# A change to a kernel

A Trainium2 kernel in raw Bass. Each change is traced through the code before it is run; then its result is given, and at the end why.

## The inputs

From the reference program:

~~~python
D_MODEL = 2048
BATCH = 1
SEQ = 512
DEPTH = 1
N_MIXERS = 4
N_HEADS = 16
HEAD_DIM = D_MODEL // N_HEADS
MLA_HEADS = 16
MLA_Q_LORA = 512
MLA_KV_LORA = 512
MLA_NOPE = 128
MLA_ROPE = 64
MLA_V = 128
ROPE_THETA = 10000.0
HGRN_EXPAND = 128
HGRN_HEADS = D_MODEL // HGRN_EXPAND
HGRN_KDIM = HGRN_EXPAND
HGRN_VDIM = D_MODEL // HGRN_HEADS
HGRN_CHUNK = 64
Q_BLOCK = 128
MOBA_BLOCK = 256
MOBA_TOPK = 3
MOBA_Q_CHUNK = 16
D_FF = 4 * D_MODEL
ALPHA = float((2 * DEPTH) ** 0.25)
BETA = float((8 * DEPTH) ** -0.25)
LN_EPS = 1e-5
RMS_EPS = 1e-6
N_MLA_LAYERS = len(range(0, DEPTH, N_MIXERS))
N_HGRN_LAYERS = len(range(1, DEPTH, N_MIXERS))
N_SB_LAYERS = len(range(2, DEPTH, N_MIXERS))
N_MOBA_LAYERS = len(range(3, DEPTH, N_MIXERS))
kernel_name = "hybrid_mla_hgrn2_stickbreak_moba_deepnorm"
F32 = jnp.float32
_drawn_inputs = setup_inputs
def setup_inputs(seed: int = 0) -> dict:
    key = jax.random.key(seed)
    ks = jax.random.split(key, 20)
    def dense(k, shape, fan_in, scale=1.0):
        return jax.random.normal(k, shape, F32) * (scale * fan_in ** -0.5)
    def gain(k, shape):
        return 1.0 + 0.05 * jax.random.normal(k, shape, F32)
    D = D_MODEL
    mla_in_w = MLA_Q_LORA + MLA_KV_LORA + MLA_ROPE
    return {
        "x": jax.random.normal(ks[0], (BATCH, SEQ, D), F32),
        "mla_w_in": dense(ks[1], (N_MLA_LAYERS, D, mla_in_w), D),
        "mla_q_norm": gain(ks[2], (N_MLA_LAYERS, MLA_Q_LORA)),
        "mla_kv_norm": gain(ks[3], (N_MLA_LAYERS, MLA_KV_LORA)),
        "mla_w_uq": dense(ks[4], (N_MLA_LAYERS, MLA_Q_LORA, MLA_HEADS * (MLA_NOPE + MLA_ROPE)), MLA_Q_LORA),
        "mla_w_ukv": dense(ks[5], (N_MLA_LAYERS, MLA_KV_LORA, MLA_HEADS * (MLA_NOPE + MLA_V)), MLA_KV_LORA),
        "mla_w_o": dense(ks[6], (N_MLA_LAYERS, MLA_HEADS * MLA_V, D), MLA_HEADS * MLA_V, BETA),
        "hgrn_w_in": dense(ks[7], (N_HGRN_LAYERS, D, 4 * D), D),
        "hgrn_lb_logits": 0.1 * jax.random.normal(ks[8], (DEPTH, D), F32),
        "hgrn_o_norm": gain(ks[9], (N_HGRN_LAYERS, D)),
        "hgrn_w_o": dense(ks[10], (N_HGRN_LAYERS, D, D), D, BETA),
        "sb_w_in": dense(ks[11], (N_SB_LAYERS, D, 3 * D), D),
        "sb_w_o": dense(ks[12], (N_SB_LAYERS, D, D), D, BETA),
        "moba_w_in": dense(ks[13], (N_MOBA_LAYERS, D, 3 * D), D),
        "moba_w_o": dense(ks[14], (N_MOBA_LAYERS, D, D), D, BETA),
        "ln_g": gain(ks[15], (DEPTH, 2, D)),
        "ln_b": 0.02 * jax.random.normal(ks[16], (DEPTH, 2, D), F32),
        "mlp_w1": dense(ks[17], (DEPTH, D, D_FF), D),
        "mlp_w2": dense(ks[18], (DEPTH, D_FF, D), D_FF, BETA),
    }
def setup_inputs(seed=0):
    import zlib
    import numpy as np
    out = dict(_drawn_inputs(seed))
    spreads = {}
    factors = {'mla_q_norm': 8.0, 'mla_kv_norm': 8.0}
    for name, (base, spread) in spreads.items():
        noise = np.random.default_rng([zlib.crc32(name.encode()), seed]).standard_normal(out[name].shape)
        drawn = base * np.exp(spread * noise) if base else spread * noise
        out[name] = __import__('jax').numpy.asarray(drawn.astype(out[name].dtype))
    for name, factor in factors.items():
        out[name] = (out[name] * factor).astype(out[name].dtype)
    return out
~~~

## The kernel

This version passes the check below. Parts that the changes do not touch are left out, as marked.

~~~python
import concourse.bass as bass
from concourse import mybir
from contextlib import ExitStack
P = 128
D = 2048
S = 512
KD = D // P
TT = S // P
LORA = 512
KL = LORA // P
HEADS = 16
PAIRS = HEADS // 2
# ... lines 13 to 25 left out
O_HB = CG * KD // 2
# ... lines 27 to 38 left out
HT = S // 2
HK = KD // 2
# ... lines 41 to 56 left out
KB = 1024
# ... lines 58 to 62 left out
                ("A21", B11, 2), ("A21", B12, 3), ("A22", B21, 2), ("A22", B22, 3)),
               (("A11", B11, 0), ("A21", B11, 2), ("A11", B12, 1), ("A21", B12, 3),
                ("A12", B21, 0), ("A22", B21, 2), ("A12", B22, 1), ("A22", B22, 3)))
def up_parts(i, u):
    return STEPS * i + (4 - STEPS) * PLAIN + u + 1
def up_steps(i, u):
    return STEPS * i + (PLAIN_STEPS - STEPS) * PLAIN + u + 1
def step_at(q, pos):
    return LAST_ORDER[pos] if q == PERIODS - 1 else pos
def mla_mlp_program(nc, xT, x, w, w_up, w_down, const, gain, ln, out):
    f32, f32r = mybir.dt.float32, mybir.dt.float32r
    ALU, ACT, AX = mybir.AluOpType, mybir.ActivationFunctionType, mybir.AxisListType
    with ExitStack() as ctx:
        arena = ctx.enter_context(nc.sbuf_tensor("arena", [P, 53200], f32))
        base = nc.sbuf_base - 53200 * 4
        place = [base]
        def sb(name, shape, dt=f32, at=None):
            size = 4
            for n in shape[1:]:
                size *= n
            if at is None:
                at = place[0]
                place[0] += size
            assert at + size <= base + 53200 * 4, name
            return nc.alloc_sbuf_tensor_at(name, shape, dt, offset=at)
        def sem(name):
            return ctx.enter_context(nc.semaphore(name))
        act_hi, act_lo = sb("act_hi", [P, KD, S], f32r), sb("act_lo", [P, KD, S], f32r)
        mid_hi, mid_lo = sb("mid_hi", [P, 8, S], f32r), sb("mid_lo", [P, 8, S], f32r)
        overlay = place[0]
        assert overlay == base + 96 * KB
        probs = sb("probs", [P, 2, SCORE_COLS])
        pt_hi = sb("pt_hi", [P, 2, SCORE_COLS], f32r)
# ... lines 96 to 103 stand in the diff
        rope_cos, rope_sin = rope_table[:, 0:S], rope_table[:, S:2 * S]
        assert place[0] <= base + 164 * KB
        q_hi, q_lo = act_hi[:, HEADS - 2:HEADS, :], act_lo[:, HEADS - 2:HEADS, :]
        x_raw = sb("x_raw", [P, KD, S], at=load_area)
        latent = sb("latent", [P, 2 * KL, S], at=overlay)
        square = sb("square", [P, KL, S], at=overlay + 4 * 2 * KL * S)
        diag = sb("diag", [P, TT, P], at=overlay + 4 * 3 * KL * S)
        raw = sb("raw", [P, RAWS, HB], at=base + 164 * KB)
        place[0] = base + 172 * KB
        w_hi, w_lo = sb("w_hi", [P, SLOTS, HB], f32r), sb("w_lo", [P, SLOTS, HB], f32r)
        table = sb("table", [P, 2 * P])
        ident = table[:, 0:P]
        mask = table[:, P:2 * P]
        ident_r, mask_r = sb("ident_r", [P, P], f32r), sb("mask_r", [P, P], f32r)
        ones = sb("ones", [P, P])
        gains = sb("gains", [P, 8 + 2 * KD])
        small = sb("small", [P, 160])
        ssq, root, inv, tmp, rstd = (small[:, 4 * i:4 * i + 4] for i in range(5))
        all_roots = (ssq, root, inv, tmp, rstd)
        nmr = small[:, 20:24]
        moments = small[:, 24:32].rearrange("p (t m) -> p t m", m=2)
        row_max = small[:, 32:40].rearrange("p (h t) -> p h t", h=2)
        neg_max = small[:, 40:48].rearrange("p (h t) -> p h t", h=2)
        row_sum = small[:, 48:56].rearrange("p (h t) -> p h t", h=2)
        inv_sum = small[:, 56:64].rearrange("p (h t) -> p h t", h=2)
        stats = small[:, 64:160].rearrange("p (t c s) -> p t c s", t=TT, c=CG)
        rows = sb("rows", [P, TT, D], at=base + 80 * KB)
        up_act = [None] * STEPS
        for step, left in enumerate(STEP_OF):
            up_act[left] = tuple(sb(f"up_{part}{left}", [P, HK, HT], f32r, at=base + (UP_ACT_AT[step] + 8 * i) * KB)
                                 for i, part in enumerate(("hi", "lo")))
        a21 = up_act[S3]
        norm_t = sb("norm_t", [P, KD, 2, HT], at=base + 112 * KB)
        sum_1 = sb("sum_1", [P, HK, HT], at=base + 80 * KB)
        sum_2 = sb("sum_2", [P, HK, HT], at=base + 88 * KB)
        b12, t3, b22_0, b11_0, b21_0, b22_1 = (sb(f"up_{name}", [P, HB], at=base + (148 + 4 * i) * KB)
                                               for i, name in enumerate(("b12", "t3", "b22_0", "b11_0", "b21_0", "b22_1")))
        b11_1, b21_1 = (sb(f"up_{name}_1", [P, HB], at=base + (134 + 4 * i) * KB) for i, name in enumerate(("b11", "b21")))
        b11, b21, b22 = (b11_0, b11_1), (b21_0, b21_1), (b22_0, b22_1)
        hidden = sb("hidden", [P, 8, HT], at=base + 112 * KB)
        h_hi, h_lo = (sb(f"h_{part}", [P, STEPS, HT], f32r, at=base + (120 + 7 * i) * KB)
                      for i, part in enumerate(("hi", "lo")))
        kept = sb("kept", [P, 3, HT], at=base + 144 * KB)
        acc = sb("acc", [P, TT, D], at=base + 80 * KB)
        down_act = [sb(f"down_act{s}", [P, 2, CK, HT], f32r, at=base + DOWN_ACT_AT[s] * KB) for s in range(STEPS)]
        residual = sb("residual", [P, 2, D // 2], at=base + 112 * KB)
        ln_rows = sb("ln_rows", [P, 2, D], at=base)
        d_b12, d_b11, d_b22_0 = (sb(f"d_{name}", [P, 2, HB], at=base + (148 + 8 * i) * KB)
                                 for i, name in enumerate(("b12", "b11", "b22_0")))
        d_b21 = sb("d_b21", [P, 2, HB], at=base + 134 * KB)
        d_t3, d_b22_1 = sb("d_t3", [P, 2, HB], at=base + 56 * KB), sb("d_b22_1", [P, 2, HB], at=base + 120 * KB)
        d_b22 = (d_b22_0, d_b22_1)
        rows_kept = nc.dram_tensor("rows_kept", (TT, P, D), f32).ap()
        acts_kept = nc.dram_tensor("acts_kept", (DOWN_CHUNKS, STEPS, P, 2, CK, HT), f32).ap()
        bank = ctx.enter_context(nc.psum_tensor("bank", [P, 8, 512], f32))
        def score_bank(h):
            return bank[:, 3 * h:3 * h + 3, :].rearrange("p b n -> p (b n)")
        x_loaded = [sem(f"x_loaded{i}") for i in range(KD // 2)]
        table_loaded, gains_loaded = sem("table_loaded"), sem("gains_loaded")
        rows_loaded = [sem(f"rows_loaded{t}") for t in range(TT)]
        stored = [sem(f"stored{t}") for t in range(TT)]
        raw_loaded = [sem(f"raw_loaded{i}") for i in range(RAWS)]
        w_hi_made, w_split, w_used = sem("w_hi_made"), sem("w_split"), sem("w_used")
        x_hi_made, x_split = sem("x_hi_made"), sem("x_split")
        consts_made = sem("consts_made")
        in_done, latent_kept, squared = sem("in_done"), sem("latent_kept"), sem("squared")
        ssq_done, var_made, root_made, dve_chain = sem("ssq_done"), sem("var_made"), sem("root_made"), sem("dve_chain")
        diag_made, inv_spread = sem("diag_made"), sem("inv_spread")
# ... lines 172 to 178 stand in the diff
        transposed, pt_hi_made, pt_split = sem("transposed"), sem("pt_hi_made"), sem("pt_split")
        pv_done, o_hi_made, o_split = sem("pv_done"), sem("o_hi_made"), sem("o_split")
        block_done, rows_added, row_stats = sem("block_done"), sem("rows_added"), sem("row_stats")
        row_scaled, t_done = sem("row_scaled"), sem("t_done")
        row_normed, gained = sem("row_normed"), sem("gained")
        out_made, out_biased = [sem(f"out_made{t}") for t in range(TT)], sem("out_biased")
        ln_spread = sem("ln_spread")
        rows_spilled = [sem(f"rows_spilled{i}") for i in range(2)]
        first_relu = sem("first_relu")
        t_act, t_dve = sem("t_act"), sem("t_dve")
        sum_made = sem("sum_made")
        up_act_hi, up_act_lo, up_act_lo_pool = sem("up_act_hi"), sem("up_act_lo"), sem("up_act_lo_pool")
        b12_loaded = sem("b12_loaded")
        b11_loaded, b21_loaded, b22_loaded = ([sem(f"{name}_loaded{i}") for i in range(2)] for name in ("b11", "b21", "b22"))
        up_t_made, up_hi, up_lo = sem("up_t_made"), sem("up_hi"), sem("up_lo")
        up_unit = sem("up_unit")
        p_kept, c21_made, c_made = sem("p_kept"), sem("c21_made"), sem("c_made")
        h_relu, h_made, h_sums = sem("h_relu"), sem("h_made"), sem("h_sums")
        h_hi_made, h_lo_made, h_stored = sem("h_hi_made"), sem("h_lo_made"), sem("h_stored")
        d_b12_loaded, d_b11_loaded, d_b21_loaded = sem("d_b12_loaded"), sem("d_b11_loaded"), sem("d_b21_loaded")
        d_b22_loaded = [sem(f"d_b22_loaded{i}") for i in range(2)]
        down_act_loaded = [sem(f"down_act_loaded{s}") for s in range(STEPS)]
        down_t_made, down_hi, down_lo, down_lo_b = sem("down_t_made"), sem("down_hi"), sem("down_lo"), sem("down_lo_b")
        down_part, evicted = sem("down_part"), sem("evicted")
        residual_loaded = [sem(f"residual_loaded{i}") for i in range(2)]
        residual_gained, residual_biased, residual_added = sem("residual_gained"), sem("residual_biased"), sem("residual_added")
        first_gains_loaded, last_gains_loaded = sem("first_gains_loaded"), sem("last_gains_loaded")
        block = ctx.enter_context(nc.Block())
        @block.sync
        def _(sp):
            def load_x(i):
                sp.dma_start(x_raw[:, 2 * i:2 * i + 2, :], xT[:, 2 * i:2 * i + 2, :]).then_inc(x_loaded[i], 16)
            sp.dma_start(raw[:, 0, :], w[0]).then_inc(raw_loaded[0], 16)
# ... lines 212 to 214 left out
            for i in range(2, KD // 2):
# ... lines 216 to 350 left out
            def store_piece(t, i):
                cols = slice(PIECE * i, PIECE * i + PIECE)
# ... lines 353 to 363 left out
        def _(pool):
            def rest(turn, s):
                pool.wait_ge(w_hi_made, SLOTS * turn + s + 1)
                pool.tensor_tensor(w_lo[:, s, :], raw[:, s % RAWS, :], w_hi[:, s, :].bitcast(f32), ALU.subtract)\
# ... lines 368 to 373 left out
            for g in range(2):
                part = slice(4 * g, 4 * g + 4)
                pool.wait_ge(up_act_hi, 3 + g)
                pool.tensor_tensor(up_act[A12][1][:, part, :], norm_t[:, HK + 4 * g:HK + 4 * g + 4, 0, :],
                                   up_act[A12][0][:, part, :].bitcast(f32), ALU.subtract).then_inc(up_act_lo_pool, 1)
            def residual_part(r):
                return residual[:, r % 2, :], slice(D // 2 * (r % 2), D // 2 * (r % 2) + D // 2)
# ... lines 381 to 396 left out
            for t in range(TT):
                for i in range(CG if t < TT - 1 else 2):
                    part = slice(PIECE * i, PIECE * i + PIECE)
# ... lines 400 to 402 left out
        def _(act):
            def weights(n, turns=0):
# ... lines 405 to 408 left out
                act.activation(w_hi[:, s, :], raw[:, s % RAWS, :], ACT.Copy).then_inc(w_hi_made, 1)
            for k in range(KD):
# ... lines 411 to 413 left out
                act.activation(act_hi[:, k, :], x_raw[:, k, :], ACT.Copy).then_inc(x_hi_made, 1)
            weights(2)
            act.dma_start(table[:, :], const[:, 0:2 * P]).then_inc(table_loaded, 16)
            act.dma_start(rope_table[:, :], const[:, 2 * P:2 * P + 2 * S]).then_inc(table_loaded, 16)
            act.dma_start(gains[:, :], gain).then_inc(gains_loaded, 16)
            act.wait_ge(table_loaded, 32)
            act.activation(ident_r[:, :], ident, ACT.Copy)
            act.activation(mask_r[:, :], mask, ACT.Copy).then_inc(consts_made, 1)
            weights(3)
            def keep_latent(j):
                weights(2 * j + SLOTS)
                act.wait_ge(in_done, j + 1)
                if j == KL:
                    act.wait_ge(ssq_done, 1)
                act.activation(latent[:, j, :], bank[:, j % 2, :], ACT.Copy)
                act.activation(square[:, j % KL, :], bank[:, j % 2, :], ACT.Square).then_inc(latent_kept, 1)
                weights(2 * j + SLOTS + 1)
            def root_of(n, cols=slice(0, TT)):
                act.wait_ge(var_made, n + 1)
                act.activation(root[:, cols], ssq[:, cols], ACT.Sqrt).then_inc(root_made, 1)
            def latent_his(g):
                for j in range(KL * g, KL * g + KL):
                    act.wait_ge(latent_scaled, j + 1)
                    act.activation(mid_hi[:, j, :], latent[:, j, :], ACT.Copy).then_inc(latent_hi, 1)
            def rope_swap(r):
                act.wait_ge(rope_done, r + 1)
                if r is not KEY:
                    act.wait_ge(rope_rotated, r)
                for q in range(4):
                    last = act.activation(swap[32 * q:32 * q + 32, :],
                                          bank[32 * (q ^ 1):32 * (q ^ 1) + 32, 0 if r is KEY else 6, :], ACT.Copy)
                last.then_inc(rope_swapped, 1)
            KEY = 0
            for j in range(KL):
                keep_latent(j)
            for j in range(KL, 6):
                keep_latent(j)
            root_of(0)
            latent_his(0)
            keep_latent(6)
            keep_latent(7)
            root_of(1)
            weights(HB_QKV + 2)
            latent_his(1)
            rope_swap(KEY)
# ... lines 459 to 469 stand in the diff
            def query(pair, h):
                proj_copy(pair, h, q_hi[:, h, :], 6 + h)
            def rope_query(pair):
                weights(HB_QKV + QKV_HB, pair)
# ... lines 474 to 480 stand in the diff
                proj_copy(pair, 2 + h, k_hi[:, h, :], 7 - h)
                if h:
                    weights(HB_QKV + QKV_HB + 2, pair)
            def values(pair):
                for i in range(2):
                    proj_copy(pair, 4 + i, v_hi[:, 2 * i:2 * i + 2, :], 7 - i)
                weights(HB_QKV + QKV_HB + 3, pair)
            def exps(pair, h):
                act.wait_ge(max_negated, 2 * pair + h + 1)
                for t in range(TT):
                    at, n = SCORE_AT[t], P * (t + 1)
                    last = act.activation(probs[:, h, at:at + n], score_bank(h)[:, at:at + n], ACT.Exp,
                                          bias=neg_max[:, h, t:t + 1], scale=SCALE, accum_out=row_sum[:, h, t:t + 1])
                last.then_inc(exped, 1)
            def prob_t_his(pair, h):
                act.wait_ge(transposed, 2 * pair + h + 1)
                for a, b in ((0, 512), (512, SCORE_COLS)):
                    act.activation(pt_hi[:, h, a:b], score_bank(h)[:, a:b], ACT.Copy).then_inc(pt_hi_made, 1)
            def head_out_hi(pair, h):
                act.wait_ge(pv_done, 2 * pair + h + 1)
                act.activation(act_hi[:, bass.ds(2 * pair + h, 1), :].rearrange("p o s -> p (o s)"), bank[:, 3 * h, :],
                               ACT.Copy).then_inc(o_hi_made, 1)
            def attention(pair, ahead):
                exps(pair, 0)
                if ahead:
                    query(pair + 1, 0)
                exps(pair, 1)
                if ahead:
                    query(pair + 1, 1)
                    rope_query(pair + 1)
                prob_t_his(pair, 0)
                if ahead:
                    key(pair + 1, 0)
# ... lines 514 to 538 left out
            def affine(n):
                a, g = n // HK, n % HK
                act.wait_ge(t_done, n + 1)
                for k in (2 * g, 2 * g + 1):
                    last = act.activation(norm_t[:, k, a, :], bank[:, 4 + n % 4, HT * (k % 2):HT * (k % 2) + HT], ACT.Identity,
                                          scale=gains[:, 8 + k:9 + k], bias=gains[:, 8 + KD + k:9 + KD + k])
                last.then_inc(t_act, 1)
            def act_his(left, source, first, g):
                part = slice(4 * g, 4 * g + 4)
                act.activation(up_act[left][0][:, part, :], source[:, first + 4 * g:first + 4 * g + 4, :], ACT.Copy)\
                    .then_inc(up_act_hi, 1)
            def plain_weights(i, n):
# ... lines 551 to 557 left out
                act.activation(w_hi[:, PLAIN_SLOT[n], :], source[:, :], ACT.Copy).then_inc(up_hi, 1)
            def up_weights(i, u, source):
# ... lines 560 to 563 left out
                act.activation(w_hi[:, UP_SLOT[u], :], source[:, :], ACT.Copy).then_inc(up_hi, 1)
# ... lines 565 to 577 left out
            def keep_product(i, n, of, after):
                act.wait_ge(up_unit, up_steps(i, after - 1))
                act.activation(kept[:, n, :], of[:, 0:HT], ACT.Copy).then_inc(p_kept, 1)
# ... lines 581 to 590 left out
            def hidden_hi(i):
# ... lines 592 to 594 left out
                act.activation(h_hi[:, :, :], hidden[:, 1:8, :], ACT.Copy).then_inc(h_hi_made, 1)
# ... lines 596 to 681 left out
            for t in range(2):
                root_of(2 + t, slice(t, t + 1))
# ... lines 684 to 688 left out
            root_of(4, slice(2, 3))
# ... lines 690 to 695 left out
            root_of(5, slice(3, 4))
# ... lines 697 to 701 left out
            for g in range(2):
                act.wait_ge(t_act, HK // 2 + g + 1)
                act.wait_ge(t_dve, HK // 2 + g + 1)
                act.activation(a21[0][:, 4 * g:4 * g + 4, :], norm_t[:, 4 * g:4 * g + 4, 1, :], ACT.Copy).then_inc(up_act_hi, 1)
# ... lines 706 to 711 left out
            def spread_ln(row, part, b):
                act.activation(bank[:, b, :], ln_rows[:, row, PIECE * part:PIECE * part + PIECE], ACT.Copy)\
                    .then_inc(ln_spread, 1)
            def down_weights(q, n):
# ... lines 716 to 730 left out
                act.activation(w_hi[:, DOWN_SLOT[n], :], source[:, ab, :], ACT.Copy).then_inc(down_hi, 1)
# ... lines 732 to 760 left out
            root_of(6, slice(0, 2))
# ... lines 762 to 764 left out
            act.wait_ge(evicted, DOWN_EVICTS * (PERIODS - 1) + 10)
            for i in range(2):
                spread_ln(1, 2 + i, i)
            for t in range(2, TT):
                root_of(5 + t, slice(t, t + 1))
                act.wait_ge(row_scaled, TT + t)
                normalise_last(t)
        @block.vector
        def _(dve):
            links = [0]
            def link(instruction):
                instruction.then_inc(dve_chain, 1)
                links[0] += 1
                dve.wait_ge(dve_chain, links[0])
            def inv_root(n, src, scale, eps, cols=slice(0, TT)):
                ssq, root, inv, tmp, rstd = (v[:, cols] for v in all_roots)
                dve.tensor_scalar(ssq, src, scale, eps, ALU.mult, ALU.add).then_inc(var_made, 1)
                dve.wait_ge(root_made, n + 1)
                link(dve.reciprocal(inv, root))
                link(dve.tensor_tensor(tmp, inv, inv, ALU.mult))
                link(dve.tensor_tensor(tmp, tmp, ssq, ALU.mult))
                link(dve.tensor_scalar(tmp, tmp, -0.5, 1.5, ALU.mult, ALU.add))
                link(dve.tensor_tensor(rstd, inv, tmp, ALU.mult))
            def inv_root_of_row(n, t):
                ssq, root, inv, tmp, rstd = (v[:, t:t + 1] for v in all_roots)
                dve.tensor_scalar(ssq, moments[:, t, 1:2], 1.0, LN_EPS, ALU.mult, ALU.add).then_inc(var_made, 1)
                dve.wait_ge(root_made, n + 1)
                link(dve.reciprocal(inv, root))
                link(dve.tensor_scalar(tmp, inv, inv, ssq, ALU.mult, ALU.mult))
                link(dve.tensor_scalar(tmp, tmp, -0.5, 1.5, ALU.mult, ALU.add))
                link(dve.tensor_scalar(rstd, inv, tmp, None, ALU.mult))
                dve.tensor_scalar(nmr[:, t:t + 1], moments[:, t, 0:1], rstd, -1.0, ALU.mult, ALU.mult).then_inc(row_scaled, 1)
            dve.memset(ones[:, :], 1.0).then_inc(consts_made, 1)
            for k in range(KD):
# ... lines 799 to 809 stand in the diff
                    dve.wait_ge(inv_spread, g)
                inv_root(g, bank[:, 2, TT * g:TT * g + TT], 1.0 / LORA, RMS_EPS)
                for t in range(TT):
                    last = dve.tensor_scalar(diag[:, t, :], ident, rstd[:, t:t + 1], None, ALU.mult)
                last.then_inc(diag_made, 1)
                dve.wait_ge(inv_spread, g + 1)
                for j in range(KL * g, KL * g + KL):
                    dve.scalar_tensor_tensor(out=latent[:, j, :], in0=latent[:, j, :], scalar=gains[:, j:j + 1],
                                             in1=bank[:, 3, :], op0=ALU.mult, op1=ALU.mult).then_inc(latent_scaled, 1)
            def latent_los(g):
                for j in range(KL * g, KL * g + KL):
                    dve.wait_ge(latent_hi, j + 1)
                    dve.tensor_tensor(mid_lo[:, j, :], latent[:, j, :], mid_hi[:, j, :].bitcast(f32), ALU.subtract)\
                       .then_inc(latent_split, 1)
            KEY = 0
            def rotate(r, b):
                dve.wait_ge(rope_swapped, r + 1)
                if r is not KEY:
                    dve.wait_ge(rope_split, r)
                dve.tensor_tensor(rot[:, :], bank[:, b, :], rope_cos, ALU.mult).then_inc(rope_cosined, 1)
                dve.tensor_tensor(swap[:, :], swap[:, :], rope_sin, ALU.mult).then_inc(rope_sined, 1)
                dve.wait_ge(rope_cosined, r + 1)
                dve.wait_ge(rope_sined, r + 1)
                dve.tensor_tensor(rot[:, :], rot[:, :], swap[:, :], ALU.add).then_inc(rope_rotated, 1)
            dve.wait_ge(gains_loaded, 16)
            scale_latent(0)
            latent_los(0)
            scale_latent(1)
            latent_los(1)
# ... lines 839 to 848 stand in the diff
            def query(pair, h):
                proj_rest(pair, h, q_lo[:, h, :], q_hi[:, h, :], 6 + h)
            def rope_query(pair):
# ... lines 852 to 858 stand in the diff
                for i in range(2):
                    part = slice(2 * i, 2 * i + 2)
                    proj_rest(pair, 4 + i, v_lo[:, part, :].rearrange("p t d -> p (t d)"),
                              v_hi[:, part, :].rearrange("p t d -> p (t d)"), 7 - i)
            def maxima(pair, h):
                dve.wait_ge(scored, 2 * pair + h + 1)
                for t in range(TT):
                    at, n = SCORE_AT[t], P * (t + 1)
                    last = dve.reduce_max(row_max[:, h, t:t + 1], score_bank(h)[:, at:at + n], AX.X)
                last.then_inc(maxed, 1)
                dve.wait_ge(maxed, 2 * pair + h + 1)
                dve.tensor_scalar(neg_max[:, h, :], row_max[:, h, :], -SCALE, None, ALU.mult).then_inc(max_negated, 1)
            def normalise(pair, h):
                dve.wait_ge(exped, 2 * pair + h + 1)
                dve.reciprocal(inv_sum[:, h, :], row_sum[:, h, :]).then_inc(sum_inverted, 1)
                dve.wait_ge(sum_inverted, 2 * pair + h + 1)
                for t in range(TT):
                    at, n = SCORE_AT[t], P * (t + 1)
                    last = dve.tensor_scalar(probs[:, h, at:at + n], probs[:, h, at:at + n], inv_sum[:, h, t:t + 1],
                                             None, ALU.mult)
                last.then_inc(normed, 1)
            def prob_t_los(pair, h):
                for i, (a, b) in enumerate(((0, 512), (512, SCORE_COLS))):
                    dve.wait_ge(pt_hi_made, 4 * pair + 2 * h + i + 1)
                    dve.tensor_tensor(pt_lo[:, h, a:b], score_bank(h)[:, a:b], pt_hi[:, h, a:b].bitcast(f32),
                                      ALU.subtract).then_inc(pt_split, 1)
            def head_out_lo(pair, h):
                dve.wait_ge(o_hi_made, 2 * pair + h + 1)
                head = bass.ds(2 * pair + h, 1)
                dve.tensor_tensor(act_lo[:, head, :].rearrange("p o s -> p (o s)"), bank[:, 3 * h, :],
                                  act_hi[:, head, :].rearrange("p o s -> p (o s)").bitcast(f32), ALU.subtract)\
                   .then_inc(o_split, 1)
            def attention(pair, ahead):
# ... lines 892 to 945 left out
            def affine(n):
                a, g = n // HK, n % HK
                dve.wait_ge(t_done, n + 1)
                for k in (2 * g, 2 * g + 1):
                    last = dve.tensor_scalar(norm_t[:, k, a, :], bank[:, 4 + n % 4, HT * (k % 2):HT * (k % 2) + HT],
                                             gains[:, 8 + k:9 + k], gains[:, 8 + KD + k:9 + KD + k], ALU.mult, ALU.add)
                last.then_inc(t_dve, 1)
            def left_lo(parts, source, first, count):
                for g in range(2):
                    part = slice(4 * g, 4 * g + 4)
                    dve.wait_ge(up_act_hi, count + g + 1)
                    dve.tensor_tensor(parts[1][:, part, :], source[:, first + 4 * g:first + 4 * g + 4, :],
                                      parts[0][:, part, :].bitcast(f32), ALU.subtract).then_inc(up_act_lo, 1)
            def up_rest(i, u):
# ... lines 960 to 962 left out
                dve.tensor_tensor(w_lo[:, s, :], source[:, :], w_hi[:, s, :].bitcast(f32), ALU.subtract).then_inc(up_lo, 1)
            def plain_rest(i, n):
                s, source = PLAIN_SLOT[n], (b11[0], b12, b21[0], b22[i])[n]
                dve.wait_ge(up_hi, 4 * i + n + 1)
                dve.tensor_tensor(w_lo[:, s, :], source[:, :], w_hi[:, s, :].bitcast(f32), ALU.subtract).then_inc(up_lo, 1)
            def b11_ready(i):
                dve.wait_ge(b11_loaded[i % 2], 16 * (i // 2 + (2 if i % 2 == 0 else 0)))
            def up_t3(i):
# ... lines 971 to 974 left out
                dve.tensor_tensor(t3[:, :], b22[i % 2][:, :], b12[:, :], ALU.subtract).then_inc(up_t_made, 1)
            def up_t1(i):
                b11_ready(i)
                dve.wait_ge(up_t_made, 4 * (i - PLAIN) + 1)
                dve.tensor_tensor(b12[:, :], b12[:, :], b11[i % 2][:, :], ALU.subtract).then_inc(up_t_made, 1)
# ... lines 980 to 983 left out
            def up_t4(i):
                dve.wait_ge(up_lo, up_parts(i, 1))
                dve.wait_ge(up_t_made, 4 * (i - PLAIN) + 3)
                dve.tensor_tensor(b21[i % 2][:, :], b21[i % 2][:, :], b11[i % 2][:, :], ALU.subtract).then_inc(up_t_made, 1)
# ... lines 988 to 992 left out
            def hidden_sums(i):
                dve.wait_ge(h_made, i + 1)
                dve.tensor_tensor(hidden[:, 4, :], hidden[:, 0, :], hidden[:, 1, :], ALU.add).then_inc(h_sums, 1)
                dve.tensor_tensor(hidden[:, 6, :], hidden[:, 2, :], hidden[:, 0, :], ALU.subtract).then_inc(h_sums, 1)
                dve.wait_ge(h_sums, 4 * i + 1)
                dve.tensor_tensor(hidden[:, 5, :], hidden[:, 4, :], hidden[:, 2, :], ALU.subtract).then_inc(h_sums, 1)
                dve.wait_ge(h_sums, 4 * i + 3)
                dve.tensor_tensor(hidden[:, 7, :], hidden[:, 3, :], hidden[:, 5, :], ALU.subtract).then_inc(h_sums, 1)
            def hidden_lo(i):
# ... lines 1002 to 1004 left out
                dve.tensor_tensor(h_lo[:, :, :], hidden[:, 1:8, :], h_hi[:, :, :].bitcast(f32), ALU.subtract)\
# ... lines 1006 to 1035 left out
            def sum_1_made():
                for g in range(2):
                    part, low = slice(4 * g, 4 * g + 4), slice(HK + 4 * g, HK + 4 * g + 4)
                    dve.tensor_tensor(sum_1[:, part, :], norm_t[:, part, 1, :], norm_t[:, low, 1, :], ALU.add)\
                        .then_inc(sum_made, 1)
            def sum_2_made():
                for g in range(2):
                    part = slice(4 * g, 4 * g + 4)
                    dve.wait_ge(sum_made, g + 1)
                    dve.tensor_tensor(sum_2[:, part, :], sum_1[:, part, :], norm_t[:, part, 0, :], ALU.subtract)\
                        .then_inc(sum_made, 1)
            def sum_4_made():
                for g in range(2):
                    part, low = slice(4 * g, 4 * g + 4), slice(HK + 4 * g, HK + 4 * g + 4)
                    dve.wait_ge(up_act_lo, 7 + g)
                    dve.tensor_tensor(sum_2[:, part, :], norm_t[:, low, 0, :], sum_2[:, part, :], ALU.subtract)\
                        .then_inc(sum_made, 1)
            def sum_3_made():
                for g in range(2):
                    part = slice(4 * g, 4 * g + 4)
                    dve.tensor_tensor(norm_t[:, part, 1, :], norm_t[:, part, 0, :], norm_t[:, part, 1, :], ALU.subtract)\
                        .then_inc(sum_made, 1)
            def down_rest(q, pos):
                s = step_at(q, pos)
                source = (d_b11, d_b21, d_b11, d_b12, d_t3, d_b22[q % 2], d_b21)[s]
                for ab, made in enumerate((down_lo, down_lo_b)):
                    n = 2 * pos + ab
                    dve.wait_ge(down_hi, UNITS * q + n + 1)
                    dve.tensor_tensor(w_lo[:, DOWN_SLOT[n], :], source[:, ab, :], w_hi[:, DOWN_SLOT[n], :].bitcast(f32),
                                      ALU.subtract).then_inc(made, 1)
            def down_t3(q):
# ... lines 1067 to 1073 left out
                for ab in range(2):
                    dve.tensor_tensor(d_t3[:, ab, :], d_b22[q % 2][:, ab, :], d_b12[:, ab, :], ALU.subtract)\
                        .then_inc(down_t_made, 1)
            def down_t1(q):
                dve.wait_ge(d_b11_loaded, 16 * (q + 1))
                for ab in range(2):
                    if q:
                        dve.tensor_tensor(d_b12[:, ab, :], d_b12[:, ab, :], d_b11[:, ab, :], ALU.subtract)\
                            .then_inc(down_t_made, 1)
                    else:
                        dve.wait_ge(down_t_made, FIRST_T_COUNT[2] + ab)
                        dve.tensor_tensor(d_b12[:, ab, :], d_b22[0][:, ab, :], d_b11[:, ab, :], ALU.subtract)\
# ... lines 1086 to 1092 left out
            def down_t4(q):
                for ab in range(2):
# ... lines 1095 to 1097 left out
                    dve.tensor_tensor(d_b21[:, ab, :], d_b21[:, ab, :], d_b11[:, ab, :], ALU.subtract)\
# ... lines 1099 to 1115 left out
            def residual_rows(r):
                t, part = r // 2, slice(D // 2 * (r % 2), D // 2 * (r % 2) + D // 2)
# ... lines 1118 to 1180 left out
            def lo_last(ab):
                n, made = 12 + ab, (down_lo, down_lo_b)[ab]
                dve.wait_ge(down_hi, UNITS * (PERIODS - 1) + n + 1)
                dve.tensor_tensor(w_lo[:, DOWN_SLOT[n], :], d_b21[:, ab, :], w_hi[:, DOWN_SLOT[n], :].bitcast(f32),
                                  ALU.subtract).then_inc(made, 1)
            def first_rows():
                two = slice(0, 2)
# ... lines 1188 to 1286 left out
        def _(pe):
# ... lines 1288 to 1290 left out
            def product(out_, a_hi, a_lo, b_hi, b_lo, start, stop, more=False):
                first_pass = pe.matmul(out_, a_hi, b_hi, start=start, stop=False, skip_group_check=more)
                if read_out[0]:
                    first_pass.then_inc(w_used, read_out[0])
                    read_out[0] = 0
                pe.matmul(out_, a_hi, b_lo, start=False, stop=False, skip_group_check=more)
                return pe.matmul(out_, a_lo, b_hi, start=False, stop=stop, skip_group_check=more)
            def stream_tile(n, slot, dst, ready=None):
                for half in range(2):
                    s = (slot + half) % SLOTS
                    pe.wait_ge(w_split, n + half + 1)
                    for kk in range(KD // 2):
                        k = half * KD // 2 + kk
                        if ready:
                            ready(k)
                        cols = slice(P * kk, P * kk + P)
                        last = product(dst, w_hi[:, s, cols], w_lo[:, s, cols], act_hi[:, k, :], act_lo[:, k, :],
                                       k == 0, k == KD - 1)
# ... lines 1309 to 1328 left out
            for j in range(2):
                def x_ready(k, j=j):
                    if j == 0:
                        pe.wait_ge(x_split, k + 1)
# ... lines 1333 to 1351 left out
            def head_tile(pair, hb, at, lat, dst, width=P):
                s = (HB_QKV + hb) % SLOTS
                pe.wait_ge(w_split, HB_QKV + QKV_HB * pair + hb + 1)
                for k in range(KL):
                    cols = slice(at + width * k, at + width * k + P)
                    last = product(dst, w_hi[:, s, cols], w_lo[:, s, cols], mid_hi[:, lat + k, :], mid_lo[:, lat + k, :],
# ... lines 1358 to 1371 left out
                pe.wait_ge(proj_split, 6 * pair + 1)
                head_tile(pair, 1, 0, 0, bank[:, 6, :]).then_inc(rope_done, 1)
                weights_read()
            def key(pair, h):
                if h == 0:
                    if first(pair):
                        pe.wait_ge(latent_split, 2 * KL)
                    pe.wait_ge(proj_split, 6 * pair + 2)
                else:
                    pe.wait_ge(rope_cosined, pair + 2)
                head_tile(pair, 2, KL * P * h, KL, bank[:, 7 - h, :]).then_inc(proj_done, 1)
                if h:
                    weights_read()
            def value(pair, i):
                s = (HB_QKV + 3) % SLOTS
                pe.wait_ge(w_split, HB_QKV + QKV_HB * pair + 4)
                pe.wait_ge(proj_split, 6 * pair + 3 + i)
                for half in range(2):
                    tok = slice(P * (2 * i + half), P * (2 * i + half) + P)
                    for k in range(KL):
                        cols = slice(2 * VDIM * k, 2 * VDIM * k + 2 * VDIM)
                        last = product(bank[:, 7 - i, 256 * half:256 * half + 256], mid_hi[:, KL + k, tok],
                                       mid_lo[:, KL + k, tok], w_hi[:, s, cols], w_lo[:, s, cols], k == 0, k == KL - 1)
                last.then_inc(proj_done, 1)
                if i:
                    weights_read()
            def scores(pair, h):
                if h == 0:
                    pe.wait_ge(proj_split, 6 * pair + 4)
                    pe.wait_ge(rope_split, pair + 2)
                if not first(pair):
                    pe.wait_ge(o_split, 2 * pair + h - 1)
                for t in range(TT):
# ... lines 1405 to 1411 stand in the diff
                pe.wait_ge(normed, 2 * pair + h + 1)
                for k in range(TT):
                    for t in range(k, TT):
                        at = PROB_T_AT[k] + P * (t - k)
                        last = pe.transpose(score_bank(h)[:, at:at + P],
                                            probs[:, h, SCORE_AT[t] + P * k:SCORE_AT[t] + P * k + P], ident)
                last.then_inc(transposed, 1)
            def weigh_values(pair, h):
                if h == 0:
                    pe.wait_ge(proj_split, 6 * pair + 6)
                pe.wait_ge(pt_split, 4 * pair + 2 * h + 2)
                for k in range(TT):
                    at, n = PROB_T_AT[k], S - P * k
                    v = slice(VDIM * h, VDIM * h + VDIM)
                    last = product(bank[:, 3 * h, P * k:S], v_hi[:, k, v], v_lo[:, k, v], pt_hi[:, h, at:at + n],
                                   pt_lo[:, h, at:at + n], k == 0, k == TT - 1)
                last.then_inc(pv_done, 1)
            def row_part(cg, parity, m, t):
                s = (HB_O + m) % SLOTS
                dst = bank[:, t + (0 if parity else 4), :]
                if m == 0 and cg >= 2:
                    pe.wait_ge(rows_added, 4 * cg - 8 + t + 1)
                for kk in range(2):
                    k = 2 * m + kk
                    tok = slice(P * t, P * t + P)
                    cols = slice(512 * kk, 512 * kk + 512)
                    last = product(dst, act_hi[:, k, tok], act_lo[:, k, tok], w_hi[:, s, cols], w_lo[:, s, cols],
                                   k == 0, k == KD - 1)
                if m == KD // 2 - 1:
                    last.then_inc(block_done, 1)
            def first_row_parts():
                pe.wait_ge(proj_split, 6 * PAIRS)
                for m in range(EARLY):
# ... lines 1445 to 1501 left out
            for cg in range(CG):
                for m in range(KD // 2 - (SLOTS if cg == CG - 1 else 0)):
                    if cg == 0 and m == KD // 2 - 1:
                        pe.wait_ge(o_split, HEADS)
                    row_block(cg, m, HB_O + KD // 2 * cg + m)
            for t in range(TT):
# ... lines 1508 to 1510 left out
                for i in range(SLOTS):
                    if t == 0:
                        pe.wait_ge(w_split, N_HB - SLOTS + i + 1)
                    row_part(CG - 1, 1, KD // 2 - SLOTS + i, t)
                    if t == TT - 1:
                        weights_read()
            def up_products(u, parity, ready=None):
                s = UP_SLOT[u]
                a_hi, a_lo = up_act[STEP_OF[u]]
                dst = bank[:, (parity, 2, parity, 3, parity, 3, parity)[u], 0:HT]
                for k in range(HK):
                    if ready and k % 4 == 0:
                        pe.wait_ge(ready[0], ready[1] + k // 4 + 1)
                    cols = slice(P * k, P * k + P)
                    last = product(dst, w_hi[:, s, cols], w_lo[:, s, cols], a_hi[:, k, :], a_lo[:, k, :],
                                   u in (0, 1, 3) and k == 0, k == HK - 1, u in (2, 4, 5, 6))
                last.then_inc(up_unit, 1)
            def plain_step(i, u, ready=None):
# ... lines 1529 to 1531 left out
                for k in range(HK):
                    if ready and k % 4 == 0:
                        pe.wait_ge(ready[0], ready[1] + k // 4 + 1)
                    cols = slice(P * k, P * k + P)
                    last = product(bank[:, b, 0:HT], w_hi[:, s, cols], w_lo[:, s, cols], a_hi[:, k, :], a_lo[:, k, :],
# ... lines 1537 to 1609 left out
            def down_part_products(s, n, parity, t):
                ab, slot = n % 2, DOWN_SLOT[n]
                a = 4 + 2 * parity
                dst = bank[:, (a, 2, a, 0, a, 0, a)[s] + t, :]
                for kk in range(2):
                    k, tok, cols = 2 * ab + kk, slice(P * t, P * t + P), slice(512 * kk, 512 * kk + 512)
                    last = product(dst, down_act[s][:, 0, k, tok], down_act[s][:, 1, k, tok], w_hi[:, slot, cols],
# ... lines 1617 to 1666 left out
def _stream(w_in, w_uq, w_ukv, w_o):
# ... lines 1668 to 1670 left out
    out[:IN_HB] = w_in.reshape(2, KD // 2, P, IN_TILES, P).transpose(3, 0, 2, 1, 4).reshape(IN_HB, P, HB)
# ... lines 1672 to 1678 left out
    out[HB_O:] = w_o.reshape(KD // 2, 2, P, CG, 512).transpose(3, 0, 2, 1, 4).reshape(O_HB, P, HB)
# ... lines 1680 to 1688 left out
def _tables():
    import numpy as np
    inv = (1.0 / (np.float32(10000.0) ** (np.arange(0, ROPE, 2, dtype=np.float32) / np.float32(ROPE)))).astype(np.float32)
    ang = inv[:, None] * np.arange(S, dtype=np.float32)[None, :]
# ... lines 1693 to 1697 left out
def kernel(x, mla_w_in, mla_q_norm, mla_kv_norm, mla_w_uq, mla_w_ukv, mla_w_o,
# ... lines 1699 to 1704 left out
    arrays = {
        "x_t": np.ascontiguousarray(x.T.reshape(KD, P, S).transpose(1, 0, 2)),
# ... lines 1707 to 1720 left out
    return r.results[0]["out_rows"].reshape(1, S, D)
~~~

## The check

Each version is built for the chip and then run in the instruction-level simulator with its race detector on. The run must end, and the outputs must be finite and agree with the reference within bounds. A version can fail by a data race, a semaphore race, a deadlock, NaN or inf, wrong values, a read of memory that it has not written, or a refusal by the build. The simulator fills memory that was never written with NaN and refuses most reads of bytes that still belong to an earlier tile. The race detector takes semaphore waits and drains, with what follows from them, as order. Queue order serves between TensorE's matmuls and transposes, except in the row-tile case below; on another engine it does not order a compute instruction's write after an earlier compute instruction's read, whatever the distance. It also counts as data races, when nothing orders them, two engines on one PSUM bank and 32-partition quadrant, reads included; two matmuls from different row tiles of one tiling mode into one bank and quadrant; and two Pool instructions in which different Q7 cores both read or both write the same 16 partitions, the cores being counted from each operand's start partition. A wait on an engine's compute instruction covers its earlier compute instructions. Most reads of SBUF or PSUM bytes last written under another tensor's name are refused, padding included.

## Change 1, to the kernel above

~~~diff
--- before.py
+++ after.py
@@ -96,8 +96,10 @@
         pt_lo = sb("pt_lo", [P, 2, SCORE_COLS], f32r)
         load_area = place[0]
         k_hi, k_lo = sb("k_hi", [P, 2, S], f32r), sb("k_lo", [P, 2, S], f32r)
-        qr_hi, qr_lo = sb("qr_hi", [P, S], f32r), sb("qr_lo", [P, S], f32r)
-        kr_hi, kr_lo = sb("kr_hi", [P, 2, S], f32r), sb("kr_lo", [P, 2, S], f32r)
+        qr = sb("qr", [P, 2, S], f32r)
+        halves = (slice(0, 64), slice(64, 128))
+        kr_hi, kr_lo = sb("kr_hi", [P, S], f32r), sb("kr_lo", [P, S], f32r)
+        place[0] += 4 * KB
         v_hi, v_lo = sb("v_hi", [P, TT, 2 * VDIM], f32r), sb("v_lo", [P, TT, 2 * VDIM], f32r)
         rot, swap = sb("rot", [P, S]), sb("swap", [P, S])
         rope_table = sb("rope_table", [P, 2 * S])
@@ -172,7 +174,6 @@
         latent_scaled, latent_hi, latent_split = sem("latent_scaled"), sem("latent_hi"), sem("latent_split")
         rope_done, rope_swapped, rope_cosined = sem("rope_done"), sem("rope_swapped"), sem("rope_cosined")
         rope_sined, rope_rotated, rope_hi, rope_split = sem("rope_sined"), sem("rope_rotated"), sem("rope_hi"), sem("rope_split")
-        zeroed = sem("zeroed")
         proj_done, proj_hi, proj_split = sem("proj_done"), sem("proj_hi"), sem("proj_split")
         scored, maxed, max_negated = sem("scored"), sem("maxed"), sem("max_negated")
         exped, sum_inverted, normed = sem("exped"), sem("sum_inverted"), sem("normed")
@@ -459,11 +460,7 @@
             weights(HB_QKV + 3)
             def key_rope_hi():
                 act.wait_ge(rope_rotated, 1)
-                act.wait_ge(zeroed, 1)
-                for h in range(2):
-                    half = slice(64 * h, 64 * h + 64)
-                    last = act.activation(kr_hi[half, h, :], rot[half, :], ACT.Copy)
-                last.then_inc(rope_hi, 1)
+                act.activation(kr_hi[:, :], rot[:, :], ACT.Copy).then_inc(rope_hi, 1)
             def proj_copy(pair, m, dst, b):
                 act.wait_ge(proj_done, 6 * pair + m + 1)
                 act.activation(dst, bank[:, b, :], ACT.Copy).then_inc(proj_hi, 1)
@@ -474,7 +471,9 @@
                 rope_swap(pair + 1)
             def rope_query_hi(pair):
                 act.wait_ge(rope_rotated, pair + 2)
-                act.activation(qr_hi[:, :], rot[:, :], ACT.Copy).then_inc(rope_hi, 1)
+                for half, h in zip(halves, range(2)):
+                    last = act.activation(qr[half, h, :], rot[half, :], ACT.Copy)
+                last.then_inc(rope_hi, 1)
             def key(pair, h):
                 if h:
                     weights(HB_QKV + QKV_HB + 1, pair)
@@ -799,11 +798,6 @@
                 dve.wait_ge(x_hi_made, k + 1)
                 dve.tensor_tensor(act_lo[:, k, :], x_raw[:, k, :], act_hi[:, k, :].bitcast(f32), ALU.subtract)\
                    .then_inc(x_split, 1)
-            dve.wait_ge(x_split, KD)
-            for part in (kr_hi, kr_lo):
-                for h in range(2):
-                    last = dve.memset(part[64 - 64 * h:128 - 64 * h, h, :].bitcast(f32), 0.0)
-            last.then_inc(zeroed, 1)
             def scale_latent(g):
                 dve.wait_ge(ssq_done, g + 1)
                 if g:
@@ -839,10 +833,7 @@
             rotate(KEY, 0)
             def key_rope_lo():
                 dve.wait_ge(rope_hi, 1)
-                for h in range(2):
-                    half = slice(64 * h, 64 * h + 64)
-                    last = dve.tensor_tensor(kr_lo[half, h, :], rot[half, :], kr_hi[half, h, :].bitcast(f32), ALU.subtract)
-                last.then_inc(rope_split, 1)
+                dve.tensor_tensor(kr_lo[:, :], rot[:, :], kr_hi[:, :].bitcast(f32), ALU.subtract).then_inc(rope_split, 1)
             def proj_rest(pair, m, lo, hi, b):
                 dve.wait_ge(proj_hi, 6 * pair + m + 1)
                 dve.tensor_tensor(lo, bank[:, b, :], hi.bitcast(f32), ALU.subtract).then_inc(proj_split, 1)
@@ -852,7 +843,9 @@
                 rotate(pair + 1, 6)
             def rope_query_lo(pair):
                 dve.wait_ge(rope_hi, pair + 2)
-                dve.tensor_tensor(qr_lo[:, :], rot[:, :], qr_hi[:, :].bitcast(f32), ALU.subtract).then_inc(rope_split, 1)
+                for half, other, h in zip(halves, halves[::-1], range(2)):
+                    last = dve.tensor_tensor(qr[other, h, :], rot[half, :], qr[half, h, :].bitcast(f32), ALU.subtract)
+                last.then_inc(rope_split, 1)
             def key(pair, h):
                 proj_rest(pair, 2 + h, k_lo[:, h, :], k_hi[:, h, :], 7 - h)
             def values(pair):
@@ -1405,7 +1398,8 @@
                     q, keys = slice(P * t, P * t + P), slice(0, P * (t + 1))
                     dst = score_bank(h)[:, SCORE_AT[t]:SCORE_AT[t] + P * (t + 1)]
                     product(dst, q_hi[:, h, q], q_lo[:, h, q], k_hi[:, h, keys], k_lo[:, h, keys], True, False)
-                    product(dst, qr_hi[:, q], qr_lo[:, q], kr_hi[:, h, keys], kr_lo[:, h, keys], False, False)
+                    pe.matmul(dst, qr[:, h, q], kr_hi[:, keys], start=False, stop=False)
+                    pe.matmul(dst, qr[halves[h], h, q], kr_lo[halves[h], keys], start=False, stop=False)
                     last = pe.matmul(dst[:, P * t:P * t + P], ident_r[:, :], mask_r[:, :], start=False, stop=True)
                 last.then_inc(scored, 1)
             def transpose_probs(pair, h):
~~~

### Trace

1. The hunks in order.
   - Allocation: `qr_hi`, `qr_lo` ([P, S]) become one `qr` [P, 2, S]. `kr_hi`, `kr_lo` shrink from [P, 2, S] to [P, S]. A 4 KiB skip and `halves` are added.
   - Semaphore `zeroed` goes.
   - ACT `key_rope_hi`: one 128-partition copy, with no wait on `zeroed`.
   - ACT `rope_query_hi`: two 64-partition copies into `qr`, the second incrementing `rope_hi`.
   - DVE: the `x_split` wait and four memsets go.
   - DVE `key_rope_lo`: one 128-partition subtract.
   - DVE `rope_query_lo`: two subtracts whose output lies in the opposite half.
   - PE `scores`: the three-matmul rope product becomes one K=128 and one K=64 matmul into `score_bank(h)`.

2. Space. The old total was 2+2 KiB for `qr_*` and 4+4 KiB for `kr_*`, so 12 KiB per partition. The new one is `qr` 2·512·4 = 4 KiB, `kr_hi` 2, `kr_lo` 2 and the skip 4, again 12 KiB. `v_hi` and everything after it keep their addresses, so the 164 KiB assertion is unaffected.

3. Content of `qr`. On ACT, h=0 writes `qr[0:64, 0]` from `rot[0:64]`, and h=1 writes `qr[64:128, 1]` from `rot[64:128]`. On DVE the zip gives (0:64, 64:128, 0), so `qr[64:128, 0] = rot[0:64] - qr[0:64, 0]`. It then gives (64:128, 0:64, 1), so `qr[0:64, 1] = rot[64:128] - qr[64:128, 1]`. Each head's column block therefore holds hi in its own half and lo in the other. All 128 partitions of both blocks are written before `rope_split` rises, so no byte of `qr` is read under the old `x_raw` name.

4. Content of `kr_hi` and the arithmetic. Does the half opposite to h hold the same key? The old code used `rot[0:64]` as head 0's key and `rot[64:128]` as head 1's. The MLA rope key is shared by all heads, and the passing scores required each half to hold that key in its query half's row order. Matching order between the two halves rests on the weight layout, whose packing lines are left out. The printed code treats both halves alike: `rope_swap` exchanges adjacent 32-row groups, and rotation uses one table for key and queries.
   For h=0, `pe.matmul(dst, qr[:, h, q], kr_hi[:, keys], ...)` gives q_hi·k_hi from rows 0–63 plus q_lo·k_hi from rows 64–127. For h=1 the roles of the rows swap. The second matmul, on `halves[h]`, reads q_hi and k_lo in both cases. These are the same three terms as `product(...)`, and the zeros are no longer needed because each block of `qr` belongs to a single head.

5. Operand legality. In the DVE subtract for h=0 both SBUF inputs start at partition 0, and for h=1 both start at 64. The Trainium skill's VectorE page makes the hang condition two SBUF inputs in different quadrants, which neither instruction has. The output starts 64 partitions away. The same page models the output quadrant separately from the inputs, with only a hold as consequence, and the kernel already moves rows between quadrants in `rope_swap` on ACT. Each new access covers 64 partitions from 0 or 64.

6. K=64 matmuls. Stationary and moving operands both start at 0 for h=0 and at 64 for h=1, which match the row-tile starts that the skill's TensorE page allows. Output is up to 512 fp32 columns in the bank range already used. Is there a row-tile collision? `score_bank(h)` is `bank[:, 3 * h:3 * h + 3, :]`: row tile 0 writes only banks 0–2 and row tile 64 only banks 3–5, on every pair (pair 0, pair 3 and pair 7 alike). No two half-height tiles share a bank. The K=128 matmuls before and after them in each group cover both row halves and are not another row tile of the 64-row mode, so queue order serves for the accumulation.

7. Accumulation flags. For each t, `product(dst, q_hi..., True, False)` starts the group. Both new matmuls use start=False over the same `dst`, and the mask matmul closes it. All four outputs have 128 columns of stationary and reach the same quadrants, so `has_written` was set by the first. `read_out` is still consumed in the first `product`, so `w_used` counts are unchanged.

8. Removed waits. Did `dve.wait_ge(x_split, KD)` protect other overwrites of `x_raw`? With SCORE_COLS = 1280 (128+256+384+512), probs and the two pt buffers occupy 30 KiB, so `load_area` is at 126 KiB and `x_raw` spans 126–158. `latent`, `square` and `diag` end at 122. The first DVE write in the span is `rot` (154–156). It follows `rope_swapped` 1, from ACT after `rope_done` 1, from PE. PE issued its first tile with `pe.wait_ge(x_split, k + 1)` up to 16, and `ssq_done` also follows that tile. Thus the DVE and ACT reads of `x_raw` are ordered before `rot`, `swap`, `kr_hi` and `kr_lo` through waits, without the removed one.

9. `zeroed`. Its remaining printed uses are all removed together, with no orphaned wait. `kr_hi` at 138–140 is written after `rope_rotated` 1, which is downstream of that same chain.

10. Counts. `rope_hi` and `rope_split` still rise once per call: key 1, pair 0 gives 2, pair 7 gives 9. `rope_query_lo` waits `pair + 2`; that wait on the second ACT copy covers the first. `scores` waits `rope_split` at `pair + 2`, reached by the second subtract, which covers the first and, through `rope_hi`, both copies.

11. Overwrites of `qr` for the next pair. ACT writes after `rope_rotated` pair+2, which DVE raises after its earlier subtracts, so its reads of the old hi halves are done. PE's score reads of the old `qr` sit before the next rope tile on the same queue; that tile's `rope_done` leads to `rope_swapped` and `rope_rotated`. The issue position of the rope tile within PE's attention is left out, but the writes happen at the same semaphore points as before, and the score reads are in the same place. ACT and DVE write disjoint halves within one pair. `rot` is rewritten only after `rope_split` r, which follows ACT's copies and DVE's subtracts.

12. Weighing. No fault appears in space, content, counts or order. The riskiest new access is the half-height matmul `qr[halves[h], h, q]` by `kr_lo[halves[h], keys]`, closed by `score_bank(h)` giving each row tile its own three banks. Next is the shared `kr_hi`, resting on the duplicated key in `rot`. A residual doubt is a builder rule on 64-row f32r operands, which the Trainium skill does not state. The forecast is a pass.

Verdict before the run: it passes the check (chance of passing: 86 in 100).

### Result

The version passed the check. It also gave the right result on a Trainium2 chip.

## Why change 1 passed

A near version failed with a data race:

~~~text
RaceCondition: Single-core race (core 0)
WRITE(rope_table_65) without proper synchronization with prior op READ(x_raw_66) which is DVE instruction #16, but this WRITE is only synchronized with DVE instructions through #0. The current op is SDMA packets on HWDGE queue of Activation (qActDynamicHW) engines 0,1,2,3,4,5,6,7,8,9,10,11,12,13,14,15 (#1 on engine 0).
Prior Instruction I-3355 : DVE TensorTensor wait:S[x_hi_made]>=15 out=[dt.float32r@act_lo_50_set+7168:[[8192, 128], [1, 512]]] in=[dt.float32@x_raw_66_set+7168:[[8192, 128], [1, 512]], dt.float32@act_hi_49_set+7168:[[8192, 128], [1, 512]]] op=AluOpType.subtract  update:S[x_split]++1
[cut]
~~~

From that version to this one:

~~~diff
--- before.py
+++ after.py
@@ -100,4 +100,5 @@
         halves = (slice(0, 64), slice(64, 128))
         kr_hi, kr_lo = sb("kr_hi", [P, S], f32r), sb("kr_lo", [P, S], f32r)
+        place[0] += 4 * KB
         v_hi, v_lo = sb("v_hi", [P, TT, 2 * VDIM], f32r), sb("v_lo", [P, TT, 2 * VDIM], f32r)
         rot, swap = sb("rot", [P, S]), sb("swap", [P, S])
~~~

The risk is where `rope_table` starts, because its DMA carries no wait on `x_split`. With SCORE_COLS taken as 1280, as in step 8 (its definition is left out), `load_area` is at 126 KiB, so `x_raw` spans 126–158 KiB. `k_hi` and `k_lo` end at 134, `qr` at 138, `kr_hi` and `kr_lo` at 142. `place[0] += 4 * KB` moves that to 146; `v_hi` and `v_lo` end at 154, `rot` and `swap` at 158. `rope_table` then starts exactly where `x_raw` ends.

Without that line `rope_table` occupies 154–158 KiB, over tiles k=14 and k=15 of `x_raw`. ACT issues `act.dma_start(rope_table[:, :], ...)` after its own copies into `act_hi`, while DVE may still be reading `x_raw` for `act_lo`. The message names that pair: WRITE(rope_table_65) against DVE #16, which reads `x_raw` at +7168 = 14·512, the k=14 tile. The write is ordered with DVE only through #0.

The rule comes from the message and the check: a DMA write needs a wait that covers another engine's earlier compute read of its bytes. In the passing version disjoint addresses supply the safety. The removed DVE wait on `x_split` never gated this DMA. Damage on the chip from the near version is not run.

The trace in hindsight. The outcome was forecast correctly, but the closest risk was missed. Step 2 decided it: 12 KiB before and after, so later addresses stay put; it never said that this keeps `rope_table` off `x_raw`. Step 8 asks only what overwrites `x_raw` from DVE and ACT compute and omits the `rope_table` DMA. Step 12 ranks only accesses ("The riskiest new access is the half-height matmul") and passes over the 4 KiB skip, without which the near run failed. Step 5's last sentence, "Each new access covers 64 partitions from 0 or 64", is false as written: `key_rope_hi`, `key_rope_lo` and the first new matmul cover 128 partitions from 0, which is also legal. The other numbers recount correctly. Step 4 (row order of the rope key), step 6 (score column offsets) and step 8 (issue of the first rope tile) rest partly on left-out lines. Step 11's left-out order is closed by printed ACT code: `exps(pair, 1)` precedes `rope_query(pair + 1)`. The run settles the 64-row f32r doubt.

To carry over. When a change shrinks buffers that overlay a load area, recompute the start of every later buffer and check whether one filled early by DMA now lands on bytes another engine is still reading. A padding line may be what keeps them apart.
